# A change to a kernel

A Trainium2 kernel in raw Bass. Each change is traced through the code before it is run; then its result is given, and at the end why.

## The inputs

From the reference program:

~~~python
D_MODEL = 1024
BATCH = 1
SEQ = 1024
DEPTH = 1
DEC_BATCH = 1
DEC_SEQ = 64
PAST_LEN = 128
CHUNK = 64
D_CONV = D_MODEL
CONV_W = 31
D_GMLP = D_MODEL
GMLP_CHUNK = 128
GMLP_GROUPS = 8
GMLP_GW = D_GMLP // GMLP_GROUPS
N_HEADS = 8
HEAD_DIM = 128
N_KV = 2
GQA_G = N_HEADS // N_KV
IDX_HEADS = 8
IDX_DIM = 64
TOPK_MAX = 256
Q_BLOCK = 128
D_FF = 4 * D_MODEL
N_BRANCH = 3
EPS = 1e-6
IN_SPLIT = (2 * D_CONV, 2 * D_GMLP, N_HEADS * HEAD_DIM, N_KV * HEAD_DIM, N_KV * HEAD_DIM,
            IDX_HEADS * IDX_DIM, IDX_DIM, IDX_HEADS, N_BRANCH * D_MODEL)
IN_COLS = 2 * D_CONV + 2 * D_GMLP + N_HEADS * HEAD_DIM + 2 * N_KV * HEAD_DIM + IDX_HEADS * IDX_DIM + IDX_DIM + IDX_HEADS + N_BRANCH * D_MODEL
kernel_name = 'hybrid_stream_conv_gmlp_dsa_step'
_drawn_inputs = setup_inputs
def setup_inputs(seed: int = 0) -> dict:
    key = jax.random.key(seed)
    ks = iter(jax.random.split(key, 40))
    nrm = lambda shape, scale: scale * jax.random.normal(next(ks), shape, jnp.float32)
    D = D_MODEL
    return {
        'x_prompt': nrm((BATCH, SEQ, D), 1.0),
        'x_sample': nrm((DEC_BATCH, DEC_SEQ, D), 1.0),
        'c_prompt': nrm((BATCH, D), 1.0),
        'c_sample': nrm((DEC_BATCH, D), 1.0),
        'cache_k': nrm((DEPTH, DEC_BATCH, PAST_LEN, N_KV, HEAD_DIM), 1.0),
        'cache_v': nrm((DEPTH, DEC_BATCH, PAST_LEN, N_KV, HEAD_DIM), 1.0),
        'cache_kidx': nrm((DEPTH, DEC_BATCH, PAST_LEN, IDX_DIM), 1.0),
        'cache_conv': nrm((DEPTH, DEC_BATCH, CONV_W - 1, D_CONV), 0.5),
        'w_ada': nrm((DEPTH, D, 6 * D), 0.5 * D ** -0.5),
        'b_ada': nrm((DEPTH, 6 * D), 0.1),
        'g_norm1': 1.0 + nrm((DEPTH, D), 0.05),
        'w_in': nrm((DEPTH, D, IN_COLS), D ** -0.5),
        'w_dw': nrm((DEPTH, CONV_W, D_CONV), CONV_W ** -0.5),
        'b_dw': nrm((DEPTH, D_CONV), 0.02),
        'ln_c_g': 1.0 + nrm((DEPTH, D_CONV), 0.05),
        'ln_c_b': nrm((DEPTH, D_CONV), 0.02),
        'w_pa': nrm((DEPTH, D_CONV, D), D_CONV ** -0.5),
        'ln_v_g': 1.0 + nrm((DEPTH, D_GMLP), 0.05),
        'ln_v_b': nrm((DEPTH, D_GMLP), 0.02),
        'w_s': nrm((DEPTH, GMLP_GROUPS, GMLP_CHUNK, GMLP_CHUNK), GMLP_CHUNK ** -0.5),
        'b_s': 1.0 + nrm((DEPTH, GMLP_GROUPS, GMLP_CHUNK), 0.1),
        'w_pb': nrm((DEPTH, D_GMLP, D), D_GMLP ** -0.5),
        'g_q': 1.0 + nrm((DEPTH, HEAD_DIM), 0.05),
        'g_k': 1.0 + nrm((DEPTH, HEAD_DIM), 0.05),
        'w_pc': nrm((DEPTH, N_HEADS * HEAD_DIM, D), (N_HEADS * HEAD_DIM) ** -0.5),
        'w_o': nrm((DEPTH, D, D), D ** -0.5),
        'g_norm2': 1.0 + nrm((DEPTH, D), 0.05),
        'w_1': nrm((DEPTH, D, D_FF), D ** -0.5),
        'b_1': nrm((DEPTH, D_FF), 0.02),
        'w_2': nrm((DEPTH, D_FF, D), D_FF ** -0.5),
        'b_2': nrm((DEPTH, D), 0.02),
    }
def setup_inputs(seed=0):
    import zlib
    import numpy as np
    out = dict(_drawn_inputs(seed))
    spreads = {}
    factors = {'cache_k': 3.787,
     'cache_v': 2.789,
     'b_dw': 8.0,
     'ln_c_g': 8.0,
     'ln_c_b': 32.914,
     'ln_v_b': 2.909,
     'b_s': 4.396,
     'g_q': 8.0,
     'b_1': 6.128,
     'b_2': 47.329,
     'g_norm2': 3.456}
    for name, (base, spread) in spreads.items():
        noise = np.random.default_rng([zlib.crc32(name.encode()), seed]).standard_normal(out[name].shape)
        drawn = base * np.exp(spread * noise) if base else spread * noise
        out[name] = __import__('jax').numpy.asarray(drawn.astype(out[name].dtype))
    for name, factor in factors.items():
        out[name] = (out[name] * factor).astype(out[name].dtype)
    return out
~~~

## The kernel

This version passes the check below. Parts that the changes do not touch are left out, as marked.

~~~python
from contextlib import ExitStack
import concourse.bass as bass
from concourse import mybir
ALU = mybir.AluOpType
ACT = mybir.ActivationFunctionType
AX_X = mybir.AxisListType.X
F32 = mybir.dt.float32
F32R = mybir.dt.float32r
I32 = mybir.dt.int32
P = 128
D = 1024
KT = D // P
SEQ, DEC, PAST = 1024, 64, 128
TT = SEQ // P
CH = 3
CW = 364
NT = CH * CW
TOK = SEQ + DEC
# ... lines 19 to 23 left out
IH, IDIM = 8, 64
# ... lines 25 to 47 left out
N_U = N_GATE + 3 * KT
N_VG = N_U + KT
N_PC = N_VG + KT
# ... lines 51 to 56 left out
R_GN1, R_BDW, R_LCG, R_LCB, R_LVG, R_LVB, R_GN2, R_B2 = (KT * i for i in range(8))
# ... lines 58 to 60 left out
R_N = R_GK + 1
# ... lines 62 to 77 left out
def wait(eng, sem, value):
    if isinstance(value, int) and value <= 0:
        return
    eng.wait_ge(sem, value)
class Order:
    def __init__(self, eng, sem):
        self.eng, self.sem, self.n = eng, sem, 0
    def mark(self, ins):
        self.n += 1
        ins.then_inc(self.sem, 1)
    def settle(self):
        self.eng.wait_ge(self.sem, self.n)
def hybrid_stream_step(nc, x_prompt, x_sample, c_prompt, c_sample, cache_k, cache_v, cache_kidx, cache_conv,
# ... lines 91 to 93 left out
                       new_k_s, new_v_s, new_ki_s, new_conv_s, new_gv_s):
    with ExitStack() as ctx:
        def sem(name):
            return ctx.enter_context(nc.semaphore(name))
        base = 16640
        at = [base]
        def put(name, shape, dt=F32, offset=None):
            size = 4
            for s in shape[1:]:
                size *= s
            if offset is None:
                offset = at[0]
                at[0] += (size + 31) // 32 * 32
            return nc.alloc_sbuf_tensor_at(name, shape, dt, offset=offset)
        o_xa = at[0]
        xa = put("xa", [P, 2, KT, NT], F32R)
# ... lines 110 to 115 stand in the diff
        score = put("score", [P, SW])
        o_ap = at[0]
        apad = put("apad", [P, KT, APW])
        xT = put("xT", [P, KT, NT], offset=o_ap)
        qiT = put("qiT", [P, IH * IDIM // P, NT], offset=o_ap)
        kiT = put("kiT", [P, NKEY], offset=o_ap + 4 * (IH * IDIM // P) * NT)
        zT = put("zT", [P, KT, NT], offset=o_ap)
        probs1 = put("probs1", [P, G, SEQ], offset=o_ap)
        kT = put("kT", [P, NKV, NKEY])
        vtok = put("vtok", [P, TT + 2, NKV * DH])
        at[0] = max(at[0], o_b + 8 * KT * NT)
# ... lines 127 to 129 left out
        st = put("st", [P, 5, (TT + 1) * P])
        ident = put("ident", [P, P])
        mean_d = put("mean_d", [P, P])
        mean_h = put("mean_h", [P, P])
        o_dist = at[0]
        dist = put("dist", [P, SEQ])
        dist01 = put("dist01", [P, 3 * P])
        wmT = put("wmT", [P, KT, P])
# ... lines 138 to 142 left out
        par = put("par", [P, R_N])
# ... lines 144 to 154 left out
        one = put("one", [P, 1])
# ... lines 156 to 168 left out
        acc = ctx.enter_context(nc.psum_tensor("acc", [P, 2, CH, 512], F32))
        aux = ctx.enter_context(nc.psum_tensor("aux", [P, 2, 512], F32))
        xT_d = nc.dram_tensor("xT_d", [P, KT, NT], F32).ap()
        gate_d = nc.dram_tensor("gate_d", [3 * KT, P, NT], F32).ap()
        u_d = nc.dram_tensor("u_d", [KT, P, NT], F32).ap()
        q_d = nc.dram_tensor("q_d", [H, P, NT], F32).ap()
        ya_d = nc.dram_tensor("ya_d", [KT, P, NT], F32).ap()
        yb_d = nc.dram_tensor("yb_d", [KT, P, NT], F32).ap()
        m_d = nc.dram_tensor("m_d", [KT, P, NT], F32).ap()
        w_load = [sem("w_load0"), sem("w_load1")]
        w_hi, w_split = sem("w_hi"), sem("w_split")
        prod = sem("prod")
        ev_act = sem("ev_act")
        ev_dve = sem("ev_dve")
        o_dve, o_pool = sem("o_dve"), sem("o_pool")
        par_ld, par_tr, par_ok = sem("par_ld"), sem("par_tr"), sem("par_ok")
        ones_ok, iota_ok, dist_ok = sem("ones_ok"), sem("iota_ok"), sem("dist_ok")
        x_ld = [sem(f"x_ld{i}") for i in range(3)]
        x_tr, x_eva, x_evd, xs_d = sem("x_tr"), sem("x_eva"), sem("x_evd"), sem("xs_d")
# ... lines 188 to 194 stand in the diff
        kw_tr, kw_ev, ki_ok = sem("kw_tr"), sem("kw_ev"), sem("ki_ok")
        kc_ld, kc_tr, kc_ev = sem("kc_ld"), sem("kc_tr"), sem("kc_ev")
        cv_ld = sem("cv_ld")
        ws_ld, ws_tr, ws_eva, ws_evd, ws_ok = (sem(n) for n in ("ws_ld", "ws_tr", "ws_eva", "ws_evd", "ws_ok"))
# ... lines 199 to 207 left out
        kv_tr, kv_ev, k_out, q_st, out_dma = sem("kv_tr"), sem("kv_ev"), sem("k_out"), sem("q_st"), sem("out_dma")
        ln_sq, ln_mm, ln_mean, ln_var, ln_rt, ln_ok = (sem(n) for n in (
            "ln_sq", "ln_mm", "ln_mean", "ln_var", "ln_rt", "ln_ok"))
        lnc_c, lnc_n, lnc_s = sem("lnc_c"), sem("lnc_n"), sem("lnc_s")
# ... lines 212 to 218 stand in the diff
        pt_tr, pt_eva, pt_evd, pv_mm = sem("pt_tr"), sem("pt_eva"), sem("pt_evd"), sem("pv_mm")
        o_hi, o_lo = sem("o_hi"), sem("o_lo")
        g_ld, br_ld, m_st = ([sem(f"{n}{j}") for j in range(2)] for n in ("g_ld", "br_ld", "m_st"))
        br_hi, br_lo, mp_ld, m_ok, m_hi, m_lo = (sem(n) for n in ("br_hi", "br_lo", "mp_ld", "m_ok", "m_hi", "m_lo"))
# ... lines 223 to 231 left out
        def stage(i, n=NT, p=P):
            return st[0:p, i, 0:n]
        def chunks(ap):
            return ap.rearrange("p (c n) -> p c n", c=CH)
        def product(s, m=P):
            return acc[0:m, s, :, 0:CW]
# ... lines 238 to 245 left out
        def dist_of(t):
            first = SEQ - P - P * (1 if t == TT else t)
# ... lines 248 to 355 left out
        def _(pool):
            own = Order(pool, o_pool)
            own.mark(nc.gpsimd.memset(ident[:, :], 0.0))
            nc.gpsimd.memset(mean_d[:, :], 1.0 / D).then_inc(ones_ok, 1)
# ... lines 360 to 363 left out
            nc.gpsimd.memset(xT[:, :, TOK:NT], 0.0).then_inc(ones_ok, 1)
# ... lines 365 to 367 left out
            def split_tile(n, count, s, m=P, k=KT):
                pool.wait_ge(w_load[s], 16 * count)
                wait(pool, prod, n - 1)
                part = raw[:, s, 0:k, 0:m]
                nc.gpsimd.tensor_tensor(whi[:, s, 0:k, 0:m], part, one[:, 0:1].unsqueeze(2).broadcast_to([P, k, m]),
                                        ALU.mult).then_inc(w_hi, 1)
                pool.wait_ge(w_hi, n + 1)
                nc.gpsimd.tensor_tensor(wlo[:, s, 0:k, 0:m], part, whi[:, s, 0:k, 0:m].bitcast(F32),
                                        ALU.subtract).then_inc(w_split, 1)
# ... lines 377 to 380 left out
            def lo_parts(x, first):
                for k in range(KT):
                    pool.wait_ge(h_hi, first + k + 1)
                    nc.gpsimd.tensor_tensor(x[:, 1, k, :], stage(1 + 3 * (k % 2)), x[:, 0, k, :].bitcast(F32),
                                            ALU.subtract).then_inc(h_lo, 1)
# ... lines 386 to 389 left out
            nc.gpsimd.affine_select(out=wmT[:, :, :], in_=wmT[:, :, :], compare_op=ALU.is_ge, fill=0.0,
                                    base=0, pattern=[[0, KT], [1, P]], channel_multiplier=-1).then_inc(ws_ok, 1)
            with pool.Fori(0, (N_GLU - 1) // 2) as i:
# ... lines 393 to 396 left out
            with pool.Fori(0, KT) as i:
                for j in range(2):
                    split_pair(N_GLU + 2, i, j)
                pool.wait_ge(ev_act, 2 * i + (N_GLU + 2))
                nc.gpsimd.tensor_tensor(apad[:, bass.ds(i, 1), HIST:HIST + SEQ], st[:, 2:3, 0:SEQ],
                                        st[:, 3:4, 0:SEQ], ALU.mult)
                nc.gpsimd.tensor_tensor(apad[:, bass.ds(i, 1), APW - DEC:APW], st[:, 2:3, SEQ:TOK],
                                        st[:, 3:4, SEQ:TOK], ALU.mult).then_inc(glu_done, 1)
            with pool.Fori(0, (N_VG - N_GATE) // 2) as i:
                for j in range(2):
                    split_pair(N_GATE + 2, i, j)
# ... lines 408 to 415 stand in the diff
                pool.wait_ge(rs_ok, i + 1)
                part = probs(a, h)
                nc.gpsimd.tensor_scalar(part, part, ri[0:part.shape[0], i % H:i % H + 1], None, ALU.mult).then_inc(pr_ok, 1)
            for b, (n0, x) in enumerate(((N_PC + 2, xb), (N_PB + 2, xa))):
                with pool.Fori(0, KT // 2) as i:
                    for j in range(2):
                        pool.wait_ge(br_hi, 2 * i + (KT * b + j + 1))
                        nc.gpsimd.tensor_tensor(x[:, 1, bass.ds(2 * i + j, 1), :], st[:, 2 + j:3 + j, 0:NT],
                                                x[:, 0, bass.ds(2 * i + j, 1), :].bitcast(F32),
                                                ALU.subtract).then_inc(br_lo, 1)
                        split_pair(n0, i, j)
            with pool.Fori(0, KT // 2) as i:
                for j in range(2):
                    pool.wait_ge(m_hi, 2 * i + (j + 1))
                    nc.gpsimd.tensor_tensor(xb[:, 1, bass.ds(2 * i + j, 1), :], st[:, 4:5, 0:NT],
                                            xb[:, 0, bass.ds(2 * i + j, 1), :].bitcast(F32),
                                            ALU.subtract).then_inc(m_lo, 1)
# ... lines 433 to 435 left out
            with pool.Fori(0, KT // 2) as i:
                for j in range(2):
                    pool.wait_ge(sq_ok, 2 * i + (KT + j + 1))
                    pool.wait_ge(sq_add, 2 * i + (j + 1))
                    nc.gpsimd.tensor_tensor(stage(2), stage(2), stage(j), ALU.add).then_inc(sq_add, 1)
                    split_pair(N_WO + 2, i, j)
            lo_parts(xb, KT)
            def hidden_lo(m, j):
                pool.wait_ge(f_hi, m + 1)
                nc.gpsimd.tensor_tensor(xf[:, 1, j, :], stage(2 + j % 2), xf[:, 0, j, :].bitcast(F32),
                                        ALU.subtract).then_inc(f_lo, 1)
# ... lines 447 to 465 left out
        def _(act):
# ... lines 467 to 469 left out
            for t in range(TT + 1):
                act.wait_ge(x_tr, 2 * t + 1)
                r = rows(t)
                nc.scalar.activation(xT[:, 0:4, P * t:P * t + r],
                                     aux[:, 0, 0:4 * r].rearrange("p (k n) -> p k n", k=4), ACT.Copy).then_inc(x_eva, 1)
            def rms_and_hi(src, x, first):
                for k in range(KT):
                    wait(act, sq_mm, first + max(k - 1, 0))
                    nc.scalar.activation(stage(k % 2), src[:, k, :], ACT.Square).then_inc(sq_ok, 1)
                act.wait_ge(sq_mm, first + KT)
                root_and_hi(x, first)
            def root_and_hi(x, first):
                nc.scalar.activation(chunks(stage(2)), product(1), ACT.Sqrt, bias=eps[:, 0:1]).then_inc(rt_ok, 1)
                for k in range(KT):
                    act.wait_ge(h_ok, first + k + 1)
# ... lines 485 to 507 left out
            def qk_tile(n, s, idx):
                act.wait_ge(prod, n + 1)
                wait(act, qk_ok, idx)
                nc.scalar.activation(chunks(stage(0)), product(s), ACT.Copy)
                nc.scalar.activation(chunks(stage(1)), product(s), ACT.Square).then_inc(ev_act, 1)
                for c in range(CH):
                    act.wait_ge(qk_mm, CH * idx + (c + 1))
                    nc.scalar.activation(st[:, 2, CW * c:CW * (c + 1)], aux[:, c % 2, 0:CW], ACT.Sqrt,
                                         bias=eps[:, 0:1]).then_inc(qk_rt, 1)
            for j in range(NKV):
                qk_tile(N_KV + j, (N_KV + j) % 2, j)
                act.wait_ge(kv_ev, CH * (j + 1))
                act.dma_start(new_k_p[0, 0, :, j, :].rearrange("(t p) d -> p t d", p=P),
                              st[:, 4, 0:SEQ].rearrange("p (t d) -> p t d", t=TT)).then_inc(k_out, 16)
                act.dma_start(new_k_s[0, 0, :, j, :], st[0:DEC, 4, SEQ:SEQ + DH]).then_inc(k_out, 16)
            for j in range(NKV):
                n = N_KV + NKV + j
                act.wait_ge(prod, n + 1)
                act.wait_ge(qk_ok, NKV)
                wait(act, kv_tr, CH * (NKV + j) if j else 0)
                nc.scalar.activation(chunks(stage(0)), product(n % 2), ACT.Copy).then_inc(ev_act, 1)
            act.wait_ge(kv_ev, CH * 2 * NKV)
            act.dma_start(new_v_p[0, 0].rearrange("(t p) n d -> p t (n d)", p=P), vtok[:, 0:TT, :]).then_inc(out_dma, 16)
            act.dma_start(new_v_s[0, 0].rearrange("j n d -> j (n d)"), vtok[0:DEC, TT + 1, :]).then_inc(out_dma, 16)
# ... lines 532 to 540 left out
            for i, (t, c, w, h) in enumerate(SCORES):
                act.wait_ge(sc_mm, i + 1)
                wait(act, sc_add, i - 1)
# ... lines 544 to 546 left out
            with act.Fori(0, KT) as i:
                act.wait_ge(prod, 2 * i + (N_GLU + 1))
                act.wait_ge(glu_done, i + 1)
                nc.scalar.activation(chunks(stage(2)), product(N_GLU % 2), ACT.Copy).then_inc(ev_act, 1)
                act.wait_ge(prod, 2 * i + (N_GLU + 2))
                nc.scalar.activation(chunks(stage(3)), product((N_GLU + 1) % 2), ACT.Sigmoid).then_inc(ev_act, 1)
            act.wait_ge(sc_add, NSC)
            def gate_pair(i):
                for j in range(2):
                    act.wait_ge(prod, 2 * i + (N_GATE + 1 + j))
                    wait(act, gate_st[j], 16 * i)
                    nc.scalar.activation(chunks(stage(j)), product((N_GATE + j) % 2), ACT.Sigmoid).then_inc(ev_act, 1)
                    act.wait_ge(ev_act, 2 * i + (N_GATE + 1 + j))
# ... lines 560 to 562 left out
            with act.Fori(1, 3 * KT // 2) as i:
                gate_pair(i)
            with act.Fori(0, KT // 2) as i:
                for j in range(2):
                    act.wait_ge(prod, 2 * i + (N_U + 1 + j))
                    act.wait_ge(gate_st[j], 16 * i + 16 * 3 * KT // 2)
                    nc.scalar.activation(chunks(stage(j)), product((N_U + j) % 2), ACT.Gelu_apprx_tanh).then_inc(ev_act, 1)
                    act.wait_ge(ev_act, 2 * i + (N_U + 1 + j))
                    act.dma_start(u_d[bass.ds(2 * i + j, 1)].rearrange("a p n -> p (a n)"), stage(j)).then_inc(gate_st[j], 16)
            for j in range(2):
                act.wait_ge(gate_st[j], 16 * 4 * KT // 2)
            act.wait_ge(ada_mm, ADA1 + MODS - MOD1)
            act.dma_start(bs_row[:, :, :], b_s[0:1]).then_inc(bs_ld, 16)
            def layer_norm_stats(src, nth):
                first = KT * nth
# ... lines 578 to 584 stand in the diff
                act.wait_ge(ln_var, nth + 1)
                nc.scalar.activation(stage(4), stage(3), ACT.Sqrt, bias=eps[:, 0:1]).then_inc(ln_rt, 1)
            act.wait_ge(conv_ok, KT)
            act.wait_ge(tail_ev, 4)
            act.dma_start(new_conv_p[0, 0], st[0:HIST, 4, 0:D]).then_inc(tl_st, 16)
            act.dma_start(new_conv_s[0, 0], st[0:HIST, 3, 0:D]).then_inc(tl_st, 16)
            layer_norm_stats(apad, 0)
            act.wait_ge(iota_ok, 1)
            nc.scalar.activation(dist[:, :], dist[:, :], ACT.Abs).then_inc(dist_ok, 1)
            def swish_pair(i):
                for j in range(2):
                    act.wait_ge(lnc_n, 2 * i + (j + 1))
                    nc.scalar.activation(stage(j), stage(j), ACT.Silu, bias=par[:, bass.ds(2 * i + (R_LCB + j), 1)],
                                         scale=par[:, bass.ds(2 * i + (R_LCG + j), 1)]).then_inc(lnc_s, 1)
                    act.wait_ge(lnc_s, 2 * i + (j + 1))
                    act.dma_start(ya_d[bass.ds(2 * i + j, 1)].rearrange("a p n -> p (a n)"), stage(j)).then_inc(ya_st[j], 16)
            with act.Fori(0, KT // 2) as i:
                swish_pair(i)
            with act.Fori(0, KT // 2) as i:
                for j in range(2):
# ... lines 605 to 633 stand in the diff
                    act.wait_ge(lg_mm, H * (t - 1))
                act.dma_start((qt, qt2)[t % 2][:, :, 0:rows(t)],
                              q_d[:, :, P * t:P * t + rows(t)].rearrange("h p n -> p h n")).then_inc(q_ld[t % 2], 16)
            load_q(0)
            load_q(1)
            def attended(a):
# ... lines 640 to 642 left out
                nc.scalar.activation(xa[:, 0, G * n:G * n + G, P * t:P * t + r],
                                     acc[:, n, 2, 0:G * r].rearrange("p (h q) -> p h q", h=G), ACT.Copy).then_inc(o_hi, 1)
            for nxt, h, a, blocks in attention_steps():
                for b in blocks:
                    i = FIRST[a] + b
                    if i % 2 == 0:
# ... lines 649 to 651 left out
                        wait(act, pv_mm, i - 1)
                        nc.scalar.activation(st[0:kr, 4, 0:G * r], aux[0:kr, 0, 0:G * r], ACT.Copy).then_inc(pt_eva, 1)
                if h == 0 and a >= 1:
                    attended(a - 1)
                if nxt is not None:
                    i = G * nxt + h
                    act.wait_ge(lg_mx, i + 1)
                    part = probs(nxt, h)
# ... lines 660 to 666 left out
            def branch_pair(b, i):
                for j in range(2):
# ... lines 669 to 672 left out
                    if b == 2:
                        wait(act, m_ok, idx - (KT + 1))
                    act.dma_start(stage(j), gate_d[bass.ds(2 * i + (gate + j), 1)].rearrange("a p n -> p (a n)"))\
                       .then_inc(g_ld[j], 16)
                    if b:
                        wait(act, m_ok, idx - KT)
                        if b == 2:
                            wait(act, m_lo, 2 * i + j)
                        act.dma_start(stage(4), m_d[bass.ds(2 * i + j, 1)].rearrange("a p n -> p (a n)")).then_inc(mp_ld, 16)
                    if b < 2:
                        wait(act, br_lo, idx - 1)
# ... lines 684 to 686 left out
                        nc.scalar.activation((xb, xa)[b][:, 0, bass.ds(2 * i + j, 1), :], st[:, 2 + j:3 + j, 0:NT],
                                             ACT.Copy).then_inc(br_hi, 1)
                        act.wait_ge(m_ok if b else ev_dve, idx + 1 - (KT if b else 0))
                        act.dma_start(m_d[bass.ds(2 * i + j, 1)].rearrange("a p n -> p (a n)"), stage(j)).then_inc(m_st[j], 16)
                    else:
                        act.wait_ge(m_ok, idx + (1 - KT))
                        nc.scalar.activation(xb[:, 0, bass.ds(2 * i + j, 1), :], st[:, 4:5, 0:NT], ACT.Copy).then_inc(m_hi, 1)
            act.wait_ge(o_lo, len(ATT))
            for b in range(3):
                if b == 1:
                    act.wait_ge(prod, N_PB)
                if b == 2:
                    act.wait_ge(prod, N_PA)
# ... lines 700 to 740 left out
        def _(dve):
            own = Order(dve, o_dve)
# ... lines 743 to 806 left out
            def norm_qk(idx, out_pieces, gain):
# ... lines 808 to 810 left out
                for out, a, b in out_pieces:
                    ins = nc.vector.scalar_tensor_tensor(out, st[:, 0, a:b], gain, st[:, 3, a:b], ALU.mult, ALU.mult)
# ... lines 813 to 836 left out
            for i, (t, c, w, h) in enumerate(SCORES):
                dve.wait_ge(sc_relu, i + 1)
                out = score_of(t)[:, c:c + w]
                part = st[0:rows(t), i % 2, 0:w]
# ... lines 841 to 887 left out
            with dve.Fori(0, KT) as i:
                row = apad[:, bass.ds(i, 1), :].rearrange("p a n -> p (a n)")
# ... lines 890 to 897 left out
                for a, b in halves:
                    nc.vector.tensor_scalar(conv[:, a:b], row[:, 1 + a:1 + b], tap[:, 1:2], par[:, bass.ds(i + R_BDW, 1)],
                                            ALU.mult, ALU.add).then_inc(conv_ch, 1)
                for m, w in enumerate(list(range(2, CONV_W)) + [0]):
                    for c, (a, b) in enumerate(halves):
                        dve.wait_ge(conv_ch, 2 * CONV_W * i + (2 * m + c + 1))
                        nc.vector.scalar_tensor_tensor(conv[:, a:b], row[:, w + a:w + b], tap[:, w:w + 1], conv[:, a:b],
                                                       ALU.mult, ALU.add).then_inc(conv_ch, 1)
# ... lines 906 to 908 left out
                nc.vector.tensor_copy(row[:, SEQ:TOK], conv[:, CONV_N - DEC:CONV_N]).then_inc(conv_ok, 1)
# ... lines 910 to 914 left out
            def layer_norm_stats(nth):
                dve.wait_ge(ln_mean, nth + 1)
                step(nc.vector.tensor_tensor(stage(3), stage(2), stage(2), ALU.mult))
                step(nc.vector.scalar_tensor_tensor(chunks(stage(3)), product(1), 1.0, chunks(stage(3)),
                                                    ALU.mult, ALU.subtract))
                nc.vector.tensor_scalar(stage(3), stage(3), 0.0, None, ALU.max).then_inc(ln_var, 1)
                dve.wait_ge(ln_rt, nth + 1)
                nc.vector.reciprocal(stage(3), stage(4)).then_inc(ln_ok, 1)
                dve.wait_ge(ln_ok, nth + 1)
# ... lines 924 to 929 left out
            def centre_pair(i):
                for j in range(2):
                    wait(dve, ya_st[j], 16 * i)
                    nc.vector.tensor_tensor(st[:, j:j + 1, 0:NT], apad[:, bass.ds(2 * i + j, 1), 0:NT], st[:, 2:3, 0:NT],
                                            ALU.subtract).then_inc(lnc_c, 1)
                    dve.wait_ge(lnc_c, 2 * i + (j + 1))
                    nc.vector.tensor_tensor(stage(j), stage(j), stage(3), ALU.mult).then_inc(lnc_n, 1)
# ... lines 937 to 939 left out
            dve.wait_ge(lnc_n, KT)
            dve.wait_ge(dist_ok, 1)
            for u, t in enumerate(STILES):
                r, w = rows(t), WIDTH[t]
                sc, bar = score_of(t), s_cand[0:r, u:u + 1].bitcast(F32)
                tie, rank, more = st[0:r, 2, 0:w], st[0:r, 3, 0:w], s_cnt[0:r, u:u + 1]
                own.mark(nc.vector.tensor_scalar(tie, sc, bar, None, ALU.is_equal))
                step(nc.vector.tensor_scalar(rank, sc, bar, 0.0, ALU.is_gt, ALU.add, accum_out=more))
                own.mark(nc.vector.tensor_scalar(more, more, -1.0, float(TOPK_S if t == TT else TOPK), ALU.mult, ALU.add))
                step(nc.vector.tensor_tensor_scan(rank, tie, tie, 0.0, ALU.add, ALU.max))
                step(nc.vector.scalar_tensor_tensor(tie, rank, more, tie, ALU.is_le, ALU.mult))
                step(nc.vector.scalar_tensor_tensor(tie, sc, bar, tie, ALU.is_gt, ALU.add))
                step(nc.vector.tensor_scalar(tie, tie, 0.5, BIG, ALU.is_lt, ALU.mult))
                step(nc.vector.tensor_tensor(sc, tie, dist_of(t), ALU.add))
            for t in range(2):
                own.mark(nc.vector.tensor_copy(dist01[:, t * P:t * P + WIDTH[t]], dist_of(t)))
            own.settle()
            for t in range(2):
                own.mark(nc.vector.memset(dist01[0:CHUNK, t * P + WIDTH[t] - CHUNK:t * P + WIDTH[t]], BIG))
# ... lines 959 to 992 stand in the diff
                dve.wait_ge(pr_exp, i + 1)
                nc.vector.reciprocal(ri[0:r, i % H:i % H + 1], rs[0:r, i % H:i % H + 1]).then_inc(rs_ok, 1)
            def attended(a):
# ... lines 996 to 998 left out
                cols = xa[:, :, G * n:G * n + G, P * t:P * t + r]
                nc.vector.tensor_tensor(cols[:, 1], acc[:, n, 2, 0:G * r].rearrange("p (h q) -> p h q", h=G),
                                        cols[:, 0].bitcast(F32), ALU.subtract).then_inc(o_lo, 1)
            for nxt, h, a, blocks in attention_steps():
                if nxt is not None:
                    i = G * nxt + h
                    t, n = ATT[nxt]
                    part = probs(nxt, h)
# ... lines 1007 to 1010 left out
                    nc.vector.scalar_tensor_tensor(part, bias_of(t), -float(2.0 ** (-8.0 * (i % H + 1) / H)),
                                                   acc[0:r, h % 2, :, :].rearrange("p c n -> p (c n)")[:, 0:w],
                                                   ALU.mult, ALU.add).then_inc(lg_ev, 1)
# ... lines 1014 to 1019 left out
                for b in blocks:
                    j = FIRST[a] + b
                    if j % 2:
# ... lines 1023 to 1025 left out
                        wait(dve, pv_mm, j - 1)
# ... lines 1027 to 1033 left out
            for b in range(3):
                def gated_pair(i):
                    for j in range(2):
                        n = (N_PC, N_PB, N_PA)[b]
                        dve.wait_ge(prod, 2 * i + (n + j + 1))
                        dve.wait_ge(g_ld[j], 16 * (i + (KT // 2 * b + 1)))
                        ins = nc.vector.tensor_tensor(chunks(stage(j)), product((n + j) % 2), chunks(stage(j)), ALU.mult)
# ... lines 1041 to 1045 left out
                        nc.vector.tensor_tensor(stage(j) if b == 1 else stage(4), stage(j), stage(4), ALU.add).then_inc(m_ok, 1)
# ... lines 1047 to 1049 left out
            with dve.Fori(0, KT // 2) as i:
                for j in range(2):
                    dve.wait_ge(prod, 2 * i + (N_WO + j + 1))
                    for part, c0, c1, g in pieces((N_WO + j) % 2):
                        row = x1T[:, bass.ds(2 * i + j, 1), c0:c1].rearrange("p a (c n) -> p (a c) n", n=part.shape[2])
                        ins = nc.vector.scalar_tensor_tensor(row, part, mod[:, g, bass.ds(2 * i + (M_G1 + j), 1)], row,
# ... lines 1056 to 1065 left out
            def hidden_group(g, last):
                for j in range(1, FG + 1 - last):
                    square(FG * g + j, j % FG)
                for j in range(KT):
                    n = N_GRP + FG - last + j
                    dve.wait_ge(prod, GT * g + (n + 1))
                    for part, c0, c1, grp in pieces(n % 2):
                        row = flat(x1T[:, j, c0:c1], part.shape[2])
                        ins = nc.vector.scalar_tensor_tensor(row, part, mod[:, grp, M_G2 + j:M_G2 + j + 1], row,
# ... lines 1075 to 1086 left out
        def _(pe):
# ... lines 1088 to 1200 left out
            def to_tokens(src, first, done):
                for m, (tiles, bank) in enumerate(((range(0, 4), 0), (range(4, 8), 1), ((TT,), 0))):
                    if m == 2:
                        pe.wait_ge(done, first + 1)
                    for q, t in enumerate(tiles):
                        part = src(t)
                        last = nc.tensor.transpose(aux[0:part.shape[1], bank, P * q:P * (q + 1)], part, ident[:, :])
                    yield last
            pe.wait_ge(kc_ev, 1)
            pe.wait_ge(ws_eva, 1)
            for j in range(NKV):
                pe.wait_ge(ev_act, N_KV + j - 1)
                gemm(N_KV + j, (N_KV + j) % 2, xa)
                if j:
                    pe.wait_ge(kv_ev, CH * j)
# ... lines 1216 to 1220 left out
            for j in range(NKV):
                n = N_KV + NKV + j
                pe.wait_ge(ev_act, n - 1)
                gemm(n, n % 2, xa)
                pe.wait_ge(ev_act, n + 1)
                pe.wait_ge(kv_ev, CH * (NKV + j))
                for last in to_tokens(lambda t: st[:, 0, P * t:P * t + rows(t)], CH * (NKV + j), kv_ev):
                    last.then_inc(kv_tr, 1)
            pe.wait_ge(kv_ev, CH * 2 * NKV)
            with pe.Fori(0, H // 2) as i:
                for j in range(2):
                    pe.wait_ge(ev_act, 2 * i + (N_Q + j - 1))
                    gemm(2 * i + (N_Q + j), (N_Q + j) % 2, xa)
                    head_means(2 * i + (NKV + j))
            pe.wait_ge(ev_act, N_GLU)
            pe.wait_ge(ki_ok, 1)
            pe.wait_ge(qk_rt, CH * (NKV + H))
            for i, (t, c, w, h) in enumerate(SCORES):
                wait(pe, sc_relu, i - 1)
                half = IDIM * (h % 2)
                nc.tensor.matmul(aux[0:rows(t), i % 2, 0:w], qiT[half:half + IDIM, h // 2, P * t:P * t + rows(t)],
                                 kiT[half:half + IDIM, kcol(t) + c:kcol(t) + c + w], start=True, stop=True).then_inc(sc_mm, 1)
# ... lines 1243 to 1250 left out
            with pe.Fori(0, (N_VG - N_GATE) // 2) as i:
                for j in range(2):
                    pe.wait_ge(ev_act, 2 * i + (N_GATE + j - 1))
                    gemm(2 * i + (N_GATE + j), (N_GATE + j) % 2, xa)
                    modulate(i, j)
            def layer_norm_sums(src, nth):
                for k in range(KT):
                    for c in range(CH):
                        nc.tensor.matmul(acc[:, 0, c, 0:CW], mean_d[:, :], src[:, k, CW * c:CW * (c + 1)],
                                         start=(k == 0), stop=(k == KT - 1))
                    pe.wait_ge(ln_sq, KT * nth + k + 1)
                    for c in range(CH):
                        last = nc.tensor.matmul(acc[:, 1, c, 0:CW], mean_d[:, :], st[:, k % 2, CW * c:CW * (c + 1)],
                                                start=(k == 0), stop=(k == KT - 1))
                    last.then_inc(ln_mm, 1)
            pe.wait_ge(conv_ok, KT)
            pe.wait_ge(ev_act, N_VG)
            pe.wait_ge(mod_ok, 4)
            for m in range(4):
                if m >= 2:
                    pe.wait_ge(tail_ev, m - 1)
                for k in range(4):
                    last = nc.tensor.transpose(aux[0:HIST, m % 2, P * k:P * (k + 1)], ctail[:, 4 * (m % 2) + k, m // 2, :],
                                               ident[:, :])
# ... lines 1275 to 1308 stand in the diff
                t, n = ATT[a]
                r, w, i = rows(t), WIDTH[t], G * a + h
                if i % H == 0:
                    pe.wait_ge(q_ld[t % 2], 16 * (t // 2 + 1))
                wait(pe, lg_ev, i - 1)
                for c in range(0, w, 512):
                    last = nc.tensor.matmul(acc[0:r, h % 2, c // 512, 0:min(512, w - c)], (qt, qt2)[t % 2][:, i % H, 0:r],
                                            kT[:, n, kcol(t) + c:kcol(t) + min(c + 512, w)], start=True, stop=True)
                last.then_inc(lg_mm, 1)
            def transposes(a, b):
# ... lines 1319 to 1321 left out
                wait(pe, (pt_eva, pt_evd)[i % 2], i // 2)
                for h in range(G):
                    if b == 0:
                        pe.wait_ge(pr_ok, G * a + h + 1)
                    last = nc.tensor.transpose(aux[0:kr, i % 2, r * h:r * (h + 1)], probs(a, h)[:, col:col + kr],
                                               ident[0:r, 0:r])
                last.then_inc(pt_tr, 1)
            def values(a, b):
# ... lines 1330 to 1334 left out
                if b == 0:
                    wait(pe, o_lo, a - 1)
                nc.tensor.matmul(acc[:, n, 2, 0:G * r], vtok[0:kr, kt, DH * n:DH * (n + 1)],
                                 st[0:kr, 4, 512 * (i % 2):512 * (i % 2) + G * r],
                                 start=(b == 0), stop=(b == len(kts) - 1)).then_inc(pv_mm, 1)
            for nxt, h, a, blocks in attention_steps():
                if nxt is not None:
                    logits(nxt, h)
                for b in blocks:
                    transposes(a, b)
                    if b:
                        values(a, b - 1)
                if a >= 0 and h == G - 1:
                    values(a, FIRST[a + 1] - FIRST[a] - 1)
            pe.wait_ge(o_lo, len(ATT))
            gemm_pairs(N_PC, KT, xa, ev_dve, 0)
            gemm_pairs(N_PB, KT, xb, ev_dve, KT, br_lo, 0)
            gemm_pairs(N_PA, KT, xa, ev_dve, 2 * KT, br_lo, KT)
            gemm_pairs(N_WO, KT, xb, ev_dve, 3 * KT, m_lo, 0)
            pe.wait_ge(sq_add, KT + 1)
            for c in range(CH):
                last = nc.tensor.matmul(acc[:, 1, c, 0:CW], mean_d[:, :], st[:, 2, CW * c:CW * (c + 1)],
# ... lines 1357 to 1360 left out
            def hidden_group(g, first, last):
                n = N_GRP
                for j in range(1, FG + 1 - last):
                    if j <= 2 and not (first and j == 2):
                        if not first:
                            pe.wait_ge(ev_dve, KT * g + (4 * KT + j - 2))
                    else:
                        pe.wait_ge(ev_act, FG * g + (N_PC + j - 1))
                    gemm(GT * g + n, n % 2, xb)
                    n += 1
                for j in range(KT):
                    if j < 2:
                        pe.wait_ge(ev_act, FG * g + (N_PC + FG - last + j))
# ... lines 1374 to 1384 left out
            for t in range(TT + 1):
                r = rows(t)
                for half, done in ((0, y_eva), (1, y_evd)):
                    wait(pe, done, t)
# ... lines 1389 to 1414 left out
~~~

## The check

Each version is built for the chip and then run in the instruction-level simulator with its race detector on. The run must end, and the outputs must be finite and agree with the reference within bounds. A version can fail by a data race, a semaphore race, a deadlock, NaN or inf, wrong values, a read of memory that it has not written, or a refusal by the build. The simulator fills memory that was never written with NaN and refuses most reads of bytes that still belong to an earlier tile.

## Change 1, to the kernel above

~~~diff
--- before.py
+++ after.py
@@ -110,6 +110,8 @@
         x1T = put("x1T", [P, KT, NT], offset=o_xa)
         xf = put("xf", [P, 2, FG, NT], F32R, offset=o_xa + 4 * KT * NT)
         wada = put("wada", [P, ADA1, KT, 2 * P], offset=o_xa)
+        vgc, vgt, mixed = (put(n, [P, 2, (TT + 1) * P], offset=o_xa + 8 * m * (TT + 1) * P)
+                           for m, n in enumerate(("vgc", "vgt", "mixed")))
         o_b = at[0]
         xb = put("xb", [P, 2, KT, NT], F32R)
         at[0] = o_b
@@ -188,7 +190,7 @@
         silu_ok, ada_mm, mod_ok = sem("silu_ok"), sem("ada_mm"), sem("mod_ok")
         ada_ld = [sem(f"ada_ld{s}") for s in range(ADA1)]
         wmod_ld = [sem("wmod_ld0"), sem("wmod_ld1")]
-        u_ld = sem("u_ld")
+        u_ld = [sem("u_ld0"), sem("u_ld1")]
         sq_ok, sq_mm, rt_ok = sem("sq_ok"), sem("sq_mm"), sem("rt_ok")
         sq_add = sem("sq_add")
         h_ok, h_hi, h_lo = sem("h_ok"), sem("h_hi"), sem("h_lo")
@@ -212,7 +214,9 @@
         ya_st = [sem("ya_st0"), sem("ya_st1")]
         tail_tr, tail_ev, tl_st = sem("tail_tr"), sem("tail_ev"), sem("tl_st")
         vg_ch, vg_ok, vg_tr, vg_ev = sem("vg_ch"), sem("vg_ok"), sem("vg_tr"), sem("vg_ev")
-        mix_mm, mix_ev, yb_ok, yb_st, gv_st = (sem(n) for n in ("mix_mm", "mix_ev", "yb_ok", "yb_st", "gv_st"))
+        mix_mm, mix_ev, yb_ok, yb_st = (sem(n) for n in ("mix_mm", "mix_ev", "yb_ok", "yb_st"))
+        gv_st = [sem("gv_st0"), sem("gv_st1")]
+        v_add = sem("v_add")
         q_ld = [sem("q_ld0"), sem("q_ld1")]
         lg_mm, lg_ev, lg_mx = sem("lg_mm"), sem("lg_ev"), sem("lg_mx")
         pr_exp, rs_ok, pr_ok = sem("pr_exp"), sem("rs_ok"), sem("pr_ok")
@@ -408,8 +412,18 @@
             pool.wait_ge(ada_mm, ADA1 + MODS - MOD1)
             nc.gpsimd.iota(dist[:, :], pattern=[[-1, SEQ]], base=SEQ - P, channel_multiplier=1,
                            allow_small_or_imprecise_dtypes=True).then_inc(iota_ok, 1)
+            pool.wait_ge(ya_st[0], 16 * KT // 2)
+            pool.wait_ge(ln_ok, 1)
+            for s in (0, 4):
+                nc.gpsimd.memset(stage(s), 0.0).then_inc(v_add, 1)
             with pool.Fori(0, KT // 2) as i:
                 for j in range(2):
+                    for m in range(2):
+                        pool.wait_ge(ln_sq, 2 * i + (KT + j + 1))
+                        pool.wait_ge(v_add, 4 * i + (2 * j + m + 1))
+                        total = st[:, 4 * m:4 * m + 1, 0:NT]
+                        part = zT[:, bass.ds(2 * i + j, 1), :] if m == 0 else st[:, 1:2, 0:NT]
+                        nc.gpsimd.tensor_tensor(total, total, part, ALU.add).then_inc(v_add, 1)
                     split_pair(N_VG + 2, i, j)
             for i in range(len(ATT) * G):
                 a, h = divmod(i, G)
@@ -578,7 +592,9 @@
                 for k in range(KT):
                     wait(act, ln_mm, first + max(k - 1, 0))
                     nc.scalar.activation(stage(k % 2), src[:, k, 0:NT], ACT.Square).then_inc(ln_sq, 1)
-                act.wait_ge(ln_mm, first + KT)
+                mean_and_root(nth)
+            def mean_and_root(nth):
+                act.wait_ge(ln_mm, KT + nth)
                 if nth == 1:
                     act.wait_ge(mask_ok, 1)
                 nc.scalar.activation(chunks(stage(2)), product(0), ACT.Copy).then_inc(ln_mean, 1)
@@ -605,29 +621,46 @@
                     act.wait_ge(prod, 2 * i + (N_VG + j + 1))
                     nc.scalar.activation(zT[:, bass.ds(2 * i + j, 1), :].rearrange("p a (c n) -> p (a c) n", c=CH),
                                          product((N_VG + j) % 2), ACT.Gelu_apprx_tanh).then_inc(ev_act, 1)
-            act.wait_ge(ev_act, N_PC)
-            act.wait_ge(ya_st[0], 16 * KT // 2)
-            act.wait_ge(ya_st[1], 16 * KT // 2)
-            layer_norm_stats(zT, 1)
-            with act.Fori(0, KT // 2) as i:
-                for j in range(2):
-                    act.wait_ge(vg_ok, 2 * i + (j + 1))
-                    act.dma_start(zT[:, bass.ds(2 * i + j, 1), :].rearrange("p a n -> p (a n)"),
-                                  u_d[bass.ds(2 * i + j, 1)].rearrange("a p n -> p (a n)")).then_inc(u_ld, 16)
-                    act.wait_ge(vg_ev, 6 * i + (3 * j + 3))
-                    act.dma_start(new_gv_s[0, 0, :, bass.ds(2 * P * i + P * j, P)],
-                                  st[0:DEC, 1, SEQ:SEQ + P]).then_inc(gv_st, 16)
+                    act.wait_ge(ev_act, 2 * i + (N_VG + j + 1))
+                    act.wait_ge(v_add, 4 * i + (2 * j + 2))
+                    act.wait_ge(ya_st[1], 16 * KT // 2)
+                    nc.scalar.activation(st[:, 1:2, 0:NT], zT[:, bass.ds(2 * i + j, 1), :], ACT.Square).then_inc(ln_sq, 1)
+            mean_and_root(1)
+            def load_u(i, j):
+                act.wait_ge(vg_ok, 2 * i + (j + 1))
+                act.dma_start(zT[:, bass.ds(2 * i + j, 1), :].rearrange("p a n -> p (a n)"),
+                              u_d[bass.ds(2 * i + j, 1)].rearrange("a p n -> p (a n)")).then_inc(u_ld[j % 2], 16)
+            def store_gv(i, j):
+                act.wait_ge(vg_ev, 6 * i + (3 * j + 3))
+                act.dma_start(new_gv_s[0, 0, :, bass.ds(2 * P * i + P * j, P)],
+                              vgt[0:DEC, j % 2, SEQ:SEQ + P]).then_inc(gv_st[j % 2], 16)
+            def store_yb(i, j):
+                wait(act, yb_ok, 2 * i + (j + 1))
+                act.dma_start(yb_d[bass.ds(2 * i + j, 1)].rearrange("a p n -> p (a n)"),
+                              zT[:, bass.ds(2 * i + j, 1), :].rearrange("p a n -> p (a n)")).then_inc(yb_st, 16)
+            def mix_pair(i, first=False, last=False):
+                for j in range(2):
+                    if not (first and j == 0):
+                        store_yb(i, j - 1)
+                    if not (last and j):
+                        load_u(i, j + 1)
+                        store_gv(i, j + 1)
                     for m, (a, b) in enumerate(((0, 512), (512, SEQ), (SEQ, TOK))):
                         act.wait_ge(mix_mm, 6 * i + (3 * j + m + 1))
                         if m == 0:
-                            act.wait_ge(yb_ok, 2 * i + (j + 1))
-                        nc.scalar.activation(st[:, 4, a:b], aux[:, (m + 1) % 2, 0:b - a], ACT.Copy).then_inc(mix_ev, 1)
-                    act.wait_ge(yb_ok, 2 * i + (j + 2))
-                    act.dma_start(yb_d[bass.ds(2 * i + j, 1)].rearrange("a p n -> p (a n)"),
-                                  zT[:, bass.ds(2 * i + j, 1), :].rearrange("p a n -> p (a n)")).then_inc(yb_st, 16)
+                            wait(act, yb_ok, 2 * i + (j - 1))
+                        nc.scalar.activation(mixed[:, j, a:b], acc[:, j, m, 0:b - a], ACT.Copy).then_inc(mix_ev, 1)
+            load_u(0, 0)
+            store_gv(0, 0)
+            mix_pair(0, first=True)
+            with act.Fori(1, KT // 2 - 1) as i:
+                mix_pair(i)
+            mix_pair(KT // 2 - 1, last=True)
+            store_yb(KT // 2 - 1, 1)
             act.wait_ge(q_st, 16 * H)
             act.wait_ge(out_dma, 16 * 4)
-            act.wait_ge(gv_st, 16 * KT)
+            for j in range(2):
+                act.wait_ge(gv_st[j], 16 * KT // 2)
             act.wait_ge(yb_st, 16 * KT)
             def load_q(t):
                 if t >= 2:
@@ -959,34 +992,45 @@
             own.settle()
             dve.sem_inc(mask_ok, 1)
             layer_norm_stats(1)
-            own.mark(nc.vector.memset(st[:, 4, TOK:NT], 0.0))
-            own.mark(nc.vector.memset(st[:, 0, NT:(TT + 1) * P], 0.0))
+            for j in range(2):
+                own.mark(nc.vector.memset(mixed[:, j, TOK:NT], 0.0))
+                own.mark(nc.vector.memset(vgc[:, j, NT:(TT + 1) * P], 0.0))
             own.settle()
-            dve.wait_ge(ln_ok, 2)
-            dve.sem_inc(yb_ok, 1)
-            def mix_pair(i):
+            def normalised(i, j):
+                row = zT[:, bass.ds(2 * i + j, 1), :].rearrange("p a n -> p (a n)")
+                out = vgc[:, j % 2, 0:NT]
+                wait(dve, vg_tr, 6 * i + 3 * (j - 1))
+                nc.vector.tensor_tensor(out, row, stage(2), ALU.subtract).then_inc(vg_ch, 1)
+                dve.wait_ge(vg_ch, 4 * i + (2 * j + 1))
+                nc.vector.tensor_tensor(out, out, stage(3), ALU.mult).then_inc(vg_ch, 1)
+                dve.wait_ge(vg_ch, 4 * i + (2 * j + 2))
+                nc.vector.tensor_scalar(out, out, par[:, bass.ds(2 * i + (R_LVG + j), 1)],
+                                        par[:, bass.ds(2 * i + (R_LVB + j), 1)], ALU.mult, ALU.add).then_inc(vg_ok, 1)
+            def by_token(i, j):
+                wait(dve, gv_st[j % 2], 16 * (i + j // 2))
+                wait(dve, mix_mm, 6 * i + 3 * (j - 1))
+                for m, (a, w) in enumerate(((0, 512), (512, 512), (SEQ, P))):
+                    dve.wait_ge(vg_tr, 6 * i + (3 * j + m + 1))
+                    nc.vector.tensor_copy(vgt[:, j % 2, a:a + w], aux[:, m % 2, 0:w]).then_inc(vg_ev, 1)
+            def mix_pair(i, last=False):
                 for j in range(2):
                     row = zT[:, bass.ds(2 * i + j, 1), :].rearrange("p a n -> p (a n)")
-                    wait(dve, vg_tr, 6 * i + 3 * j)
-                    nc.vector.tensor_tensor(stage(0), row, stage(2), ALU.subtract).then_inc(vg_ch, 1)
-                    dve.wait_ge(vg_ch, 4 * i + (2 * j + 1))
-                    nc.vector.tensor_tensor(stage(0), stage(0), stage(3), ALU.mult).then_inc(vg_ch, 1)
-                    dve.wait_ge(vg_ch, 4 * i + (2 * j + 2))
-                    nc.vector.tensor_scalar(stage(0), stage(0), par[:, bass.ds(2 * i + (R_LVG + j), 1)],
-                                            par[:, bass.ds(2 * i + (R_LVB + j), 1)], ALU.mult, ALU.add).then_inc(vg_ok, 1)
-                    wait(dve, gv_st, 16 * (2 * i + j))
-                    wait(dve, mix_mm, 6 * i + 3 * j)
-                    for m, (a, w, r) in enumerate(((0, 512, P), (512, 512, P), (SEQ, P, P))):
-                        dve.wait_ge(vg_tr, 6 * i + (3 * j + m + 1))
-                        nc.vector.tensor_copy(st[0:r, 1, a:a + w], aux[0:r, m % 2, 0:w]).then_inc(vg_ev, 1)
+                    if not last:
+                        normalised(i, j + 2)
+                    if not (last and j):
+                        by_token(i, j + 1)
                     dve.wait_ge(mix_ev, 6 * i + (3 * j + 3))
-                    dve.wait_ge(u_ld, 16 * (2 * i + (j + 1)))
-                    nc.vector.tensor_tensor(row, row, stage(4), ALU.mult).then_inc(yb_ok, 1)
+                    dve.wait_ge(u_ld[j], 16 * (i + 1))
+                    nc.vector.tensor_tensor(row, row, mixed[:, j, 0:NT], ALU.mult).then_inc(yb_ok, 1)
+            normalised(0, 0)
+            normalised(0, 1)
+            by_token(0, 0)
             mix_pair(0)
-            with dve.Fori(1, KT // 2) as i:
+            with dve.Fori(1, KT // 2 - 1) as i:
                 mix_pair(i)
-            dve.wait_ge(gv_st, 16 * KT)
-            own.settle()
+            mix_pair(KT // 2 - 1, last=True)
+            for j in range(2):
+                dve.wait_ge(gv_st[j], 16 * KT // 2)
             dve.wait_ge(yb_st, 16 * KT)
             def one_over_sum(i):
                 r = rows(i // H)
@@ -1275,34 +1319,51 @@
                 last.then_inc(tail_tr, 1)
             layer_norm_sums(apad, 0)
             pe.wait_ge(ln_ok, 1)
-            pe.wait_ge(lnc_n, KT)
             gemm_pairs(N_VG, KT, xa, ev_act, N_VG)
             pe.wait_ge(ev_act, N_PC)
-            layer_norm_sums(zT, 1)
+            pe.wait_ge(v_add, 2 * KT + 2)
+            for m in range(2):
+                for c in range(CH):
+                    last = nc.tensor.matmul(acc[:, m, c, 0:CW], mean_d[:, :], st[:, 4 * m, CW * c:CW * (c + 1)],
+                                            start=True, stop=True)
+            last.then_inc(ln_mm, 1)
             pe.wait_ge(ln_ok, 2)
             pe.wait_ge(tail_ev, 4)
             pe.wait_ge(bs_ld, 16)
             pe.wait_ge(ws_ok, 1)
-            def mix_pair(i):
-                for j in range(2):
+            def transposed(i, j, m):
+                if m == 0:
                     pe.wait_ge(vg_ok, 2 * i + (j + 1))
-                    wait(pe, mix_ev, 6 * i + 3 * j)
-                    for last in to_tokens(lambda t: st[:, 0, P * t:P * (t + 1)], 6 * i + 3 * j, vg_ev):
-                        last.then_inc(vg_tr, 1)
+                    wait(pe, vg_ev, 6 * i + 3 * j)
+                if m == 2:
+                    pe.wait_ge(vg_ev, 6 * i + (3 * j + 1))
+                for q, t in enumerate((range(0, 4), range(4, 8), (TT,))[m]):
+                    last = nc.tensor.transpose(aux[:, m % 2, P * q:P * (q + 1)], vgc[:, j % 2, P * t:P * (t + 1)], ident[:, :])
+                last.then_inc(vg_tr, 1)
+            def mix_pair(i, last_pair=False):
+                for j in range(2):
+                    more = not (last_pair and j)
+                    if more:
+                        transposed(i, j + 1, 0)
+                        transposed(i, j + 1, 1)
                     g = bass.ds(2 * i + j, 1)
+                    pe.wait_ge(vg_ev, 6 * i + (3 * j + 3))
+                    wait(pe, mix_ev, 6 * i + 3 * (j - 1))
                     for m, tiles in enumerate((range(0, 4), range(4, 8), (TT,))):
-                        bank = (m + 1) % 2
-                        pe.wait_ge(vg_ev, 6 * i + (3 * j + min(m + 2, 3)))
-                        if m == 2:
-                            pe.wait_ge(mix_ev, 6 * i + (3 * j + 1))
                         for q, t in enumerate(tiles):
                             r = rows(t)
-                            out = aux[:, bank, P * q:P * q + r]
-                            nc.tensor.matmul(out, st[:, 1, P * t:P * (t + 1)], wmT[:, g, 0:r], start=True, stop=False)
+                            out = acc[:, j, m, P * q:P * q + r]
+                            nc.tensor.matmul(out, vgt[:, j, P * t:P * (t + 1)], wmT[:, g, 0:r], start=True, stop=False)
                             last = nc.tensor.matmul(out, ones_row[:, :], bs_row[:, g, 0:r], start=False, stop=True)
                         last.then_inc(mix_mm, 1)
-            with pe.Fori(0, KT // 2) as i:
+                        if more and m == 0:
+                            transposed(i, j + 1, 2)
+            for m in range(3):
+                transposed(0, 0, m)
+            mix_pair(0)
+            with pe.Fori(1, KT // 2 - 1) as i:
                 mix_pair(i)
+            mix_pair(KT // 2 - 1, last_pair=True)
             pe.wait_ge(ev_act, N_PC)
             pe.wait_ge(mix_ev, CH * KT)
             def logits(a, h):
~~~

### Trace

1. The hunks, in order.
- New `vgc`, `vgt`, `mixed`, each `[P, 2, 1152]` fp32, placed over `xa`.
- `u_ld` and `gv_st` become pairs; `v_add` is new.
- Pool zeroes `stage(0)` and `stage(4)` and adds `zT` rows and squares from `stage(1)` into them.
- ACT splits off `mean_and_root`, waiting `ln_mm >= KT + nth`.
- ACT squares into `stage(1)` inside the VG loop; its mix loop is pipelined and reads `acc[:, j, m]`.
- DVE gets `normalised`, `by_token`; the initial `yb_ok` increment and a final `own.settle()` go.
- PE drops `wait_ge(lnc_n, KT)`, takes the means with six matmuls, transposes into `aux`, mixes into `acc`.

2. Space and aliasing. Each new tensor is 2 × 1152 × 4 = 9216 bytes; offsets 0, 9216, 18432; end 27648, inside the 69888 bytes of `xa`. Do the DVE memsets into `vgc` and `mixed` meet the VG gemms reading `xa`? The memsets follow `layer_norm_stats(1)`, whose `ln_mean >= 2` follows `ln_mm >= 9`, raised by a matmul after those gemms. The Trainium skill (TensorE: Matmul & The Clock Gate) states that matmuls start and end in program order, so the reads are over. The later write `attended` into `xa` follows attention matmuls that PE issues after `mix_ev >= 24`; DVE's `o_lo` write follows `gv_st[j] >= 64` and `yb_st >= 128`.

3. Pool's memsets. Is `stage(0)` free? `ya_st[0] >= 64` means all four stores from it landed. `stage(4)` was last read by `reciprocal(stage(3), stage(4))`, covered by `ln_ok >= 1`. The store `new_conv_p` from `st[0:HIST, 4]` signals `tl_st`, whose waits are left out; ACT's `Sqrt` of `nth = 0` writes that slot earlier in the chain. DVE's masking uses slots 2 and 3 only.

4. The `v_add` counts. The two memsets make increments 1 and 2. With k = 2i + j, add (k, m) is increment 2k + m + 3 and waits `v_add >= 2k + m + 1`.
- k = 0, m = 0 waits 1 (slot 0 memset); m = 1 waits 2 (slot 4 memset).
- k = 3, m = 0 waits 7, which is add (2, 0); m = 1 waits 8, add (2, 1).
- k = 7, m = 1 waits 16 and makes 18.
Each add waits for the previous writer of its own total. PE's `v_add >= 2 * KT + 2` = 18 is the full count. All increments come from Pool, on the same partitions.

5. ACT's square of k. `ev_act >= N_VG + k + 1` is its own Gelu. `v_add >= 2k + 2` is add (k − 1, 1), the last reader of `stage(1)`; for k = 0 it is both memsets. `ya_st[1] >= 64` covers the swish stores. Pool waits `ln_sq >= 8 + k + 1`, and the first norm made 8 increments, so the value matches.

6. A cycle through `split_pair`? Pool trip k waits square k, which needs `prod >= N_VG + k + 1`, so split N_VG + k. Pool splits N_VG + 2 + k after those adds; splits N_VG and N_VG + 1 come from the earlier loop starting at `N_GATE + 2`. The lead of two tiles stays, so nothing waits backwards.

7. The removed `pe.wait_ge(lnc_n, KT)`. The gemms write `acc`; readers of the first norm's `acc` are ACT's copy of `product(0)` and DVE's read of `product(1)`, both before `ln_ok >= 1`, which PE still waits. The `zT` writes over `apad` are on ACT after the swish loop, whose last trip waits `lnc_n >= 8`. That wait closes it.

8. `mean_and_root`. nth = 0 waits 8 as before; nth = 1 waits 9, the single new increment. `mean_d` holds 1/D, so a matmul over per-partition totals of eight rows gives the mean over 1024 channels. Each matmul has its own bank with `start=True`. `ev_act >= N_PC` frees `acc`. `mask_ok` still guards `stage(2)`. The `Sqrt` into `stage(4)` follows `ln_var >= 2`, after the matmul read.

9. DVE, with k = 2i + j.
- `normalised(k)` waits `vg_tr >= 3(k − 1)`, all transposes of k − 2, the prior reader of its slot. k = 0 gives −3 and k = 1 gives 0, skipped; k = 7 (i = 2, j = 3) gives 18. `vg_ch` waits 2k + 1, 2k + 2, and calls come in order 0 to 7.
- `by_token(k)`: k = 2 waits `gv_st[0] >= 16`, k = 3 waits `gv_st[1] >= 16`, k = 7 waits 48; one store per slot is in flight. `mix_mm >= 3(k − 1)` covers the matmuls of k − 2.
- The multiply waits `mix_ev >= 3k + 3` and `u_ld[j] >= 16(i + 1)`. Load k + 2 shares the semaphore; ACT issues it after `store_yb(k)` waits `yb_ok >= k + 1`, so after multiply k.
- `mixed[:, j, 1088:1092]` and `vgc[:, j, 1092:1152]` come from the memsets; `vgt` is written over all 1152 columns.

10. PE and `aux`. `transposed(k, 0)` waits `vg_ev >= 3k`, every copy of k − 1, freeing both banks; m = 1 follows in order; m = 2 waits 3k + 1, the bank 0 copy. While DVE copies bank 1, PE writes bank 0. The first transposes follow `tail_ev >= 4`.

11. PE and `acc`. Tile k uses banks `[j, 0..2]`. `mix_ev >= 3(k − 1)` frees them from k − 2, and the first use follows `ln_ok >= 2`. Groups within a bank open and close in turn. ACT reads bank m after `mix_mm >= 3k + m + 1` while PE writes m + 1. ACT's `yb_ok >= k − 1` is multiply k − 2 under the new count without the initial increment.

12. A cycle in the pipeline? Step k of DVE runs `normalised(k + 2)`, `by_token(k + 1)`, multiply k. `by_token(k + 1)` m = 2 needs `vg_tr >= 3k + 6`, issued by PE after mix k, m = 0, which needs `vg_ev >= 3k + 3` and `mix_ev >= 3k − 3`, both from earlier steps. ACT step k waits `yb_ok >= k`, `vg_ok >= k + 2`, `vg_ev >= 3k + 6`, then copies; DVE reaches all of these before waiting `mix_ev`. For k = 0: `vg_tr` 6, `vg_ev` 6, `mix_ev` 3, `yb_ok` 1. For k = 7 the guards skip tile 8. Totals: `vg_ok` 8, `vg_ev` 24, `gv_st` 64 each, `yb_st` 128.

13. Hand-over to attention. PE's `pt` transposes into `aux` come after its last `vg_ev >= 24` wait; `logits` follows `mix_ev >= 24`. The dropped `own.settle()` had no new marks since the earlier settle. `probs1` over `zT` is written by DVE after `yb_st >= 128`. Operands are legal: Pool touches SBUF only, and PSUM reads are fp32.

14. Weighing. No fault follows from the printed lines. The riskiest new access is Pool's accumulation into slots 0 and 4 against ACT's rewrite of slot 1, closed by `act.wait_ge(v_add, 4 * i + (2 * j + 2))` and Pool's own `v_add` wait. The remaining doubt lies in the left-out `tl_st` waits. The forecast is a pass.

Verdict before the run: it passes the check (chance of passing: 66 in 100).

### Result

The version read memory that it had not written, or went out of bounds.

~~~text
RuntimeError: Attempt to read data for sbuf tensor xa_49 (id: 6) accessed memory that's potentially conflicting with
  - vgc_53 (line 107, 
~~~

## Trying a fix

The message says that a read of `xa` meets bytes that still belong to `vgc`; it is cut after `vgc_53`, where line 107 appears. Change 1 lays `vgc`, `vgt` and `mixed` over bytes 0 to 27648 of `xa`. A row of `xa` is 1092 columns, or 4368 bytes, but `attended` rewrites only columns 0 to 1087, since `rows(TT)` is 64. The last four columns sit at bytes 4352 and 8720 in `vgc`, 13088 and 17456 in `vgt`, 21824 and 26192 in `mixed`. The N_PC gemms likely read all 1092 columns. Plane 1 starts at byte 34944 and is untouched; `xb`, and `xa` for N_PA, are filled to NT. A repair can rewrite these tails of plane 0 after the last use of the three tensors. Moving them needs unseen space, so DVE writes zeros after its `gv_st` and `yb_st` waits, before `o_lo` releases PE.

~~~diff
--- before.py
+++ after.py
@@ -1033,4 +1033,6 @@
                 dve.wait_ge(gv_st[j], 16 * KT // 2)
             dve.wait_ge(yb_st, 16 * KT)
+            zero_src = mean_d[:, 0:KT * (NT - TOK)].rearrange("p (k n) -> p k n", k=KT)
+            nc.vector.tensor_tensor(xa[:, 0, :, TOK:NT], zero_src, zero_src, ALU.subtract)
             def one_over_sum(i):
                 r = rows(i // H)
~~~

At the new write, DVE has passed `vg_tr` 24, `mix_ev` 24, both `gv_st` at 64 and `yb_st` at 128, so no reader of the three tensors remains. Its result is finite zero in the four pad columns, and later `o_lo` increments order it before the PE gemms. `mean_d` stays live and needs no new space. No count changes. The risks are the F32R output form and a second fault in left-out lines. Chance of passing: 83 in 100.

The patched version passed the check.

The run confirms that renewing the tails of `xa[:, 0]` before the N_PC gemms ends the refused read; the patched version was not run on a chip. The patch cures the fault and keeps all of change 1, at the price of one more DVE instruction before attention. "likely read all 1092 columns" guesses at the left-out gemm body. Plane 1 needs no such write, and no other printed place does.

## Why change 1 failed

The rule is the simulator's, from the check's description and the message: most reads under one tensor of bytes last written under another are refused, even where they hold finite values. Before the change, no printed line wrote over `xa` through another tensor between `lo_parts` and `gemm_pairs(N_PC, KT, xa, ev_dve, 0)`, so its pad likely kept what `root_and_hi` and `lo_parts` wrote. On the chip, the stale finite values would likely reach only pad columns of the product, so likely only the checker objects.

The trace in hindsight. Step 2 went wrong. It checked sizes and the order of accesses, ending with "The later write `attended` into `xa` follows attention matmuls" and the order of DVE's `o_lo` write. Those orderings hold, but the step never asked whether these writes renew all of `xa`, nor who reads `xa` next. The printed code showed the gap: `attended` writes `P * t:P * t + r`, while `TOK:NT` is left for a later gemm. Step 9 checked the pad columns of `mixed` and `vgc` but not those of `xa`, and step 13 traced the hand-over for `aux`, `acc` and `probs1` without the pad of `xa`. Step 14's "No fault follows from the printed lines" is therefore false, and both its "riskiest new access" and its doubt about `tl_st` pointed elsewhere. The patched version passes with the semaphore counts of steps 4 to 12 unchanged.

To carry over. When a scratch tensor is placed over a buffer that is read again later, list every column that the later read covers and the scratch tensor overwrote, pad columns such as `TOK:NT` included, and check that each is rewritten under the buffer's own name before that read.
